# A change to a kernel

A Trainium2 kernel in raw Bass. Each change is traced through the code before it is run; then its result is given, and at the end why.

## The inputs

From the reference program:

~~~python
D_MODEL = 1024
BATCH = 1
SEQ = 256
DEPTH = 2
N_MIXERS = 4
N_META = 16
Q_BLOCK = 128
EPS = 1e-6
POOL_WINDOWS = (2, 4, 8, 16)
N_POOL_GROUPS = len(POOL_WINDOWS)
POOL_GROUP = D_MODEL // N_POOL_GROUPS
N_HEADS = 16
HEAD_DIM = D_MODEL // N_HEADS
MLA_HEADS = 16
MLA_Q_RANK = 384
MLA_KV_RANK = 256
MLA_NOPE = 64
MLA_ROPE = 32
MLA_V = 64
ROPE_THETA = 10000.0
D_FF = ((-(-8 * D_MODEL // 3) + 255) // 256) * 256
DEPTH_2 = 1
GRID_W = 64
CTX_LEN = 256
HEAD_DIM_2 = 64
NA_HEADS = 8
NA_WIDTH = NA_HEADS * HEAD_DIM_2
NA_WIN_H = 8
NA_WIN_W = 16
HY_WIDTH = D_MODEL // 2
HY_ORDER = 2
HY_SHORT = 3
HY_EMB = 33
HY_BANDS = (HY_EMB - 1) // 2
HY_FFN = 64
HY_FAST_DECAY = 0.3
HY_SLOW_DECAY = 1.5
HY_TARGET = 1e-2
HY_FILTER_SCALE = 0.008
HY_PROJ = (HY_ORDER + 1) * HY_WIDTH
FFN_HIDDEN = -(-(8 * D_MODEL) // (3 * 256)) * 256
N_MOD = 6
RMS_EPS = 1e-6
NEG_INF = -1e30
IN_WIDTH = 3 * NA_WIDTH + HY_PROJ + 2 * D_MODEL
_drawn_inputs = setup_inputs
def setup_inputs(seed=0):
    out = dict(first_inputs(seed))
    for name, value in second_inputs(seed + 1).items():
        if name != "x":
            out[name + "_2"] = value
    return out
def setup_inputs(seed=0):
    import zlib
    import numpy as np
    out = dict(_drawn_inputs(seed))
    spreads = {}
    factors = {'norm_mix': 2.685,
     'norm_ffn': 3.273,
     'pool_scale': 3.194,
     'final_norm': 2.719,
     'norm1_g_2': 8.0,
     'norm2_g_2': 31.6,
     'na_rpb_2': 64.0,
     'hy_conv_b_2': 8.0,
     'hy_sin_freq_2': 8.0,
     'final_g_2': 7.871}
    for name, (base, spread) in spreads.items():
        noise = np.random.default_rng([zlib.crc32(name.encode()), seed]).standard_normal(out[name].shape)
        drawn = base * np.exp(spread * noise) if base else spread * noise
        out[name] = __import__('jax').numpy.asarray(drawn.astype(out[name].dtype))
    for name, factor in factors.items():
        out[name] = (out[name] * factor).astype(out[name].dtype)
    return out
~~~

## The kernel

This version passes the check below. Parts that the changes do not touch are left out, as marked.

~~~python
from contextlib import ExitStack
import numpy as np
import concourse.bass as bass
from concourse import mybir
ACT = mybir.ActivationFunctionType
ALU = mybir.AluOpType
F32 = mybir.dt.float32
F32R = mybir.dt.float32r
# ... lines 9 to 14 stand in the diff
        self.sem, self.n, self.at = sem, 0, {}
class Issued:
    def __init__(self, inst):
        self.inst = inst
    def then_inc(self, signal, *moments, by=1):
        signal.n += by
        for m in moments:
            if self.inst is None:
                assert m not in signal.at, m
                signal.at[m] = signal.n
            assert signal.at[m] == signal.n, m
        if self.inst is not None:
            self.inst.then_inc(signal.sem, by)
class Engine:
    def __init__(self, e=None):
        self.e, self.seen, self.loaded = e, {}, None
        self.next_half, self.over, self.spent = 0, set(), 0
    def wait_ge(self, signal, moment):
        if self.e is None:
            return
        value = signal.at[moment]
        if self.seen.get(id(signal), 0) < value:
            self.e.wait_ge(signal.sem, value)
            self.seen[id(signal)] = value
    def table(self, name):
        if self.loaded != name:
            self.loaded = name
            if self.e is not None:
                self.e.preload_act_table_set(name)
    def act(self, out, src, func, **kw):
        return Issued(self.e and self.e.activation(out, src, func, **kw))
    def tt(self, out, a, b, op):
        return Issued(self.e and self.e.tensor_tensor(out, a, b, op))
    def stt(self, out, in0, scalar, in1, op0, op1):
        return Issued(self.e and self.e.scalar_tensor_tensor(out=out, in0=in0, scalar=scalar, in1=in1, op0=op0, op1=op1))
    def ts(self, out, src, s1, s2, op0, op1=None):
        if op1 is None:
# ... lines 52 to 76 left out
D, DT, T1, TR, M0 = 1024, 8, 272, 256, 16
FT = 22
# ... lines 79 to 86 left out
class Stream:
# ... lines 88 to 133 left out
    def slots(self):
        first, last = self.half_of(("gate", 0)), self.half_of(("out", 0))
        order = list(range(6))
        self.slot, self.before, holds = {}, {}, {}
        self.freed5 = None
        for h in range(self.halves):
# ... lines 140 to 146 left out
            if h == 11:
                todo.append(("w3", 0))
            if h == 29:
                todo.append(("w3", 1))
            for x in todo:
                s = order.pop(0)
                order.append(s)
                self.slot[x], self.before[x] = s, holds.get(s)
                holds[s] = x
    def raws(self):
        ahead = {}
        for n in range(1, 9):
            ahead.setdefault(1 + (4 + 2 * n) + 2, []).append(("ada", n))
        for d in range(7):
            ahead.setdefault(23 + (22 * (d + 1) + 15) // 16 + 1, []).append(("ada", 9 + d))
        for j in range(8):
            ahead.setdefault(50 + (2 + 2 * j) + 2, []).append(("ada", 16 + j))
        ahead.setdefault(6, []).append(("w3", 0))
        ahead.setdefault(15, []).append(("w3", 1))
        self.loads = [(("w", 0), 0), (("w", 1), 1), (("w", 2), 2), (("dft0", 0), 0), (("w", 3), 3), (("ada", 0), 4)]
        k = 0
        for c in range(4, self.halves // 2):
            for x in ahead.get(c, []) + [("w", c)]:
                self.loads.append((x, (1, 0, 2)[k % 3]))
                k += 1
        self.raw, self.raw_before, holds = {}, {}, {}
        for x, s in self.loads:
            self.raw[x], self.raw_before[x] = s, holds.get(s)
            holds[s] = x
class Kernel:
    def __init__(self, nc, ins, out):
        self.nc, self.ins, self.out = nc, ins, out
        self.ctx = ExitStack()
        self.S = {n: Signal(self.ctx.enter_context(nc.semaphore(n))) for n in SIGNALS}
        self.W = Stream()
        self.names = 0
        self.kd = nc.dram_tensor("spectra", [2, 128, 2048], F32, kind="Internal").ap()
        self.memory()
    def at(self, name, off, cols, dt=F32, parts=128):
        self.names += 1
# ... lines 187 to 199 stand in the diff
        self.sb_end = nc.sbuf_usable_end - self.sb0
        o = 0
        def put(name, cols, dt=F32, parts=128):
            nonlocal o
            t = self.at(name, o, cols, dt, parts)
            o += 4 * cols
            return t
        self.cst = self.cols = put("cst", 384)
        self.ident = self.cst[:, NCOLS:NCOLS + 128]
        self.identb = put("identb", 128, BF16)
        self.ones = put("ones", 128)
        self.mod = put("mod", 96)
        self.csil = put("csil", DT * 32)
        self.R = [put(f"r{i}", T1) for i in range(2)]
# ... lines 214 to 226 stand in the diff
        put = self.area(self.w0, self.sb_end)
# ... lines 228 to 234 stand in the diff
        self.memory_filters()
        self.memory_sb()
        self.memory_context()
        self.memory_second()
        self.memory_tail()
    def hidden(self, n):
        return (self.at("hh", self.h0, FT * n, F32R), self.at("hl", self.h0 + 4 * FT * n, FT * n, F32R))
    def memory_start(self):
        put = self.area(self.h0, self.w0)
        self.xtok = [put(f"xt{j}", 1024, F32, ROWS[j]) for j in range(3)]
        self.al = [self.at(f"al{j}", self.h0 + 4096 * j, 1024, F32R, ROWS[j]) for j in range(3)]
        self.ah = [put(f"ah{j}", 1024, F32R, ROWS[j]) for j in range(3)]
        self.sqt = [put(f"sqt{j}", 1024, F32, ROWS[j]) for j in range(2)]
        self.band = put("band", 12 * T1, F32R, 96)
        self.H = [self.hidden(T1), self.hidden(TR), self.hidden(TR)]
    def memory_filters(self):
        put = self.area(self.w1, self.w_tail)
        mlp = self.area(self.w1, self.w1 + 16384)
        self.fz = mlp("fz", 384, parts=64)
# ... lines 254 to 260 stand in the diff
        self.tf, self.tg = put("tf", 512), put("tg", 512)
        self.evs, self.odd = [put(f"ev{i}", 512) for i in (0, 1)], put("odd", 512)
    def col(self, name, i=0, n=1):
        c = COLS[name] + i
        return self.cols[:, c:c + n]
    def xs(self, n, t0=0, w=None):
        w = w or n
        return ([self.XH[:, d * n + t0:d * n + t0 + w] for d in range(DT)],
                [self.XL[:, d * n + t0:d * n + t0 + w] for d in range(DT)])
    def x_tile(self, d, t0, n):
        return self.X[:, d * T1 + t0:d * T1 + t0 + n]
    def sync_load(self, D, x):
        kind, n = x
        slot = self.W.raw[x]
        before = self.W.raw_before[x]
        if before is not None:
            b = before[1]
            if before[0] == "w":
                for h in (2 * b, 2 * b + 1):
                    D.wait_ge(self.low_signal(h), ("half", h))
            elif before[0] == "ada":
                D.wait_ge(self.S["ada_p"], ("mm", b))
            elif before[0] == "dft0":
                D.wait_ge(self.S["filt_g"], ("tabs",))
            else:
                D.wait_ge(self.S["w_lo_pool"], ("w3", b))
        if slot == 3:
            D.wait_ge(self.S["pooled"], ("pooled", 7))
        src = {"w": lambda: self.ins["w"][n], "ada": lambda: self.ins["ada"][n], "dft0": lambda: self.ins["dft0"],
               "w3": lambda: self.ins["w3"][n]}[kind]()
        t = self.raw[slot]
        D.dma(t[:, :src.shape[-1]], src).then_inc(self.S[f"raw{slot}"], x, by=16)
    def on_pool(self, h):
        g = self.W.half_of(("gate", 0))
        return h < 2 or (g <= h < g + 16 and (h - g) % 3 == 2)
    def low_signal(self, h):
        return self.S["w_lo_pool" if self.on_pool(h) else "w_lo"]
    def half_spent(self, E, use):
        b = self.W.before[use]
        if b is None:
# ... lines 301 to 305 left out
        else:
            E.wait_ge(self.S["hy_v"], ("ml", 3))
# ... lines 308 to 321 left out
    def casts(self, A, spent):
        W = self.W
        while A.next_half < W.halves:
            b = W.before[("half", A.next_half)]
            if b is not None and not (b[1] < spent if b[0] == "half" else b in A.over):
# ... lines 327 to 331 left out
        s = self.W.slot[use]
        E.wait_ge(self.S["w_hi"], use)
        E.tt(self.wl[s][:, :], src, self.wh[s][:, :].bitcast(F32), ALU.subtract).then_inc(signal, use)
    def rests(self, V, spent, late=False):
        W = self.W
        if late:
            V.spent, spent = spent, V.spent
        V.spent = max(V.spent, spent)
        while V.next_half < W.halves:
            b = W.before[("half", V.next_half)]
            if b is not None and not (b[1] < spent if b[0] == "half" else b in V.over):
                break
            h = V.next_half
            if not self.on_pool(h):
                self.rest(V, ("half", h), self.S["w_lo"])
            V.next_half += 1
    def project(self, P, name, out, xh, xl, tile, lo=0, hi=None):
        W = self.W
        total = W.tiles[name]
        hi = total if hi is None else hi
        for t in range(lo, hi):
            i = W.base[name] + t
            h, c = i // 8, slice(128 * (i % 8), 128 * (i % 8) + 128)
            s = W.slot[("half", h)]
            P.wait_ge(self.low_signal(h), ("half", h))
            if tile is not None:
                P.wait_ge(*tile(t))
            P.mm(out, self.wh[s][:, c], xh[t], t == 0, False)
            P.mm(out, self.wl[s][:, c], xh[t], False, False)
            o = P.mm(out, self.wh[s][:, c], xl[t], False, t == total - 1)
            moments = []
            if i % 8 == 7:
                moments.append(("half", h))
            if t == total - 1:
                moments.append(name)
            if moments:
                o.then_inc(self.S["proj"], *moments)
# ... lines 369 to 381 stand in the diff
        self.mask = area("mask", 136, BF16)
        self.us = [area(f"u{i}", T1) for i in range(4)]
        self.cs = [area(f"c{i}", T1) for i in range(3)]
# ... lines 385 to 399 stand in the diff
        self.VH, self.VL = put("vvh", 2048, F32R), put("vvl", 2048, F32R)
        self.Z, self.G1, self.G2 = put("z", 1024), put("g1", 1024), put("g2", 1024)
        self.cmask, self.skew = put("cmask", 256), [put("skew0", 384)]
        w = self.area(self.w0 + 12 * T1, self.w1)
        self.rope, self.tmp = w("rope", 640), [w(f"tmp{i}", 256) for i in range(3)]
        w = self.area(self.w1, self.sb_end)
        self.nat = [(w(f"nath{i}", 512, F32R), w(f"natl{i}", 512, F32R)) for i in range(2)]
        self.QQ = [tuple(w(f"q{n}{i}", 256, F32R) for n in ("uh", "ul", "rh", "rl")) for i in range(2)]
        self.nat.append((w("nath2", 512, F32R), w("natl2", 512, F32R)))
# ... lines 409 to 415 stand in the diff
        self.vhv = self.VH[:, :].rearrange("p (k c) -> p k c", k=4)
        self.vlv = self.VL[:, :].rearrange("p (k c) -> p k c", k=4)
    def memory_tail(self):
        hb = self.area(self.h0, self.w0)
        self.SA, self.SH = hb("sgna", 2048), hb("sghy", 2048)
        self.KS = [hb(f"ks{i}", 2048) for i in range(2)]
        hb("skip", 3072)
        self.ab = [hb("ab0", 512)]
        x = self.area(self.w0 + 12 * T1, self.w1)
        self.ab += [x(f"ab{i}", 512) for i in (1, 2, 3)]
        for i, k in enumerate((5, 11)):
# ... lines 427 to 438 stand in the diff
        self.emptied[bank] = emptied
        return self.ps[bank]
    def next_bank(self, P, name, emptied):
        b = self.banks[self.ring % len(self.banks)]
        self.ring += 1
        self.bank[name] = b
        return self.claim(P, b, emptied)
    def norm_square(self, A, N, d, t0, n, prev, table=None):
        S, x = self.S, self.x_tile(d, t0, n)
        if table:
            A.table(table)
        A.wait_ge(S["x_add"], (N, d))
        if d == 0:
            if prev:
                A.wait_ge(S["norm_p"], ("sum", prev))
            A.act(self.acc[:, :n], x, ACT.Square).then_inc(S["norm_a"], ("sq", N, d))
        else:
            if d > 2:
                A.wait_ge(S["norm_g"], ("acc", N, d - 2))
            A.act(self.sq[d % 2][:, :n], x, ACT.Square).then_inc(S["norm_a"], ("sq", N, d))
    def norm_acc(self, G, N, d, n):
        S = self.S
        G.wait_ge(S["norm_a"], ("sq", N, d))
        if d > 1:
            G.wait_ge(S["norm_g"], ("acc", N, d - 1))
        G.tt(self.acc[:, :n], self.acc[:, :n], self.sq[d % 2][:, :n], ALU.add).then_inc(S["norm_g"], ("acc", N, d))
    def norm_sum(self, P, N, n):
        S = self.S
        ps = self.claim(P, 7, (S["norm_v"], ("u", N)))[:, :n]
        P.wait_ge(S["st_v"], ("ones",))
        P.wait_ge(S["norm_g"], ("acc", N, 6))
        P.mm(ps, self.ones[:, :], self.acc[:, :n], True, False)
        P.wait_ge(S["norm_a"], ("sq", N, 7))
        P.mm(ps, self.ones[:, :], self.sq[1][:, :n], False, True).then_inc(S["norm_p"], ("sum", N))
    def rsqrt_act(self, A, N, ps, n, prev):
        S, (a, b, c) = self.S, self.rt
# ... lines 475 to 482 left out
        S, (a, b, c) = self.S, self.rt
# ... lines 484 to 501 left out
    def add_x(self, V, N, d, t0, n, src, name, scale=None):
        S, x = self.S, self.x_tile(d, t0, n)
        V.wait_ge(S["proj"], name)
        if scale is None:
# ... lines 506 to 509 left out
        S = self.S
# ... lines 511 to 518 left out
        S = self.S
# ... lines 520 to 540 left out
        S, s = self.S, slice(d * T1, (d + 1) * T1)
# ... lines 542 to 545 left out
        S, sm, X = self.S, self.small, self.X
# ... lines 547 to 624 left out
    def start_act(self, A):
        S, sm = self.S, self.small
# ... lines 627 to 666 left out
        def odd(d):
# ... lines 668 to 672 left out
        high(3), high(4), high(5), sq(0), even(0), high(6), sq(1), gained(1), high(7), odd(1), sq(2), even(2)
        A.wait_ge(S["raw0"], ("dft0", 0))
        A.act(self.tb[0][:, :], self.raw[0][:, :512], ACT.Copy).then_inc(S["filt_a"], ("tabs",))
        sq(3), gained(3), sq(4), odd(3), even(4), sq(5), gained(5), sq(6), even(6), odd(5)
        self.one_cast(A)
        sq(7), gained(7), odd(7)
# ... lines 679 to 683 left out
        S = self.S
# ... lines 685 to 711 left out
        S, name = self.S, ("up", L, f, i)
# ... lines 713 to 717 left out
            tile = lambda t: (S["norm_g" if t % 2 else "norm_v"], ("xl", "f0", t))
        self.project(P, name, self.ps[self.bank[name]][:, :n], xh, xl, tile, lo, hi)
    def up_act(self, A, L, n, f, between=None):
        S, (g, u, hf) = self.S, self.fr[f % 2]
# ... lines 722 to 730 left out
    def up_dve(self, V, L, N, R, n, f, between=None):
        S, (g, u, hf) = self.S, self.fr[f % 2]
        if f > 1:
            V.wait_ge(S["ffn_v"], ("hl", L, f - 2))
# ... lines 735 to 751 left out
        V.tt(self.H[L][1][:, s], hf[:, :n], self.H[L][0][:, s].bitcast(F32), ALU.subtract).then_inc(
            S["ffn_v"], ("hl", L, f))
    def down_group(self, P, L, N, n, d):
        S, name = self.S, ("down", L, d)
        b = self.next_bank(P, name, (S["x_add"], (N, d)))
        hh, hl = [[t[:, f * n:(f + 1) * n] for f in range(FT)] for t in self.H[L]]
        self.project(P, name, b[:, :n], hh, hl, lambda f: (S["ffn_v"], ("hl", L, f)))
# ... lines 759 to 788 left out
        S = self.S
# ... lines 790 to 842 left out
        S = self.S
# ... lines 844 to 857 left out
        S = self.S
# ... lines 859 to 866 left out
        S, arg, tt, kk = self.S, self.farg, self.ftt, self.fkk
# ... lines 868 to 887 left out
    def mlp_act(self, A, layer):
        S = self.S
# ... lines 890 to 894 left out
        if layer:
            A.wait_ge(S["filt_a"], ("hid", 1))
            A.act(self.hst[0:64, :], self.hid[:, :], ACT.Copy).then_inc(S["filt_a"], ("hst",))
    def mlp_rest(self, V):
        S = self.S
        V.wait_ge(S["filt_a"], ("hst",))
        V.tt(self.hst[64:128, :], self.hid[:, :], self.hst[0:64, :].bitcast(F32), ALU.subtract).then_inc(
            S["filt_v"], ("hst",))
    def taps_pe(self, P, n, tt):
        S, W = self.S, self.W
        s = W.slot[("w3", n)]
        P.wait_ge(S["filt_v"], ("hst",))
        P.wait_ge(S["w_lo_pool"], ("w3", n))
        for dr in (0, 1):
            bank = self.claim(P, 3 + dr, (S["filt_v"], ("tg" if dr else "tf", n, tt)))
            c = slice(512 * dr, 512 * (dr + 1))
            t = self.hst[:, 128 * tt:128 * (tt + 1)]
# ... lines 912 to 914 left out
    def taps_dve(self, V, n, tt):
        S, dc, c = self.S, self.decay[:, 512 * tt:512 * (tt + 1)], COLS["hy_m"] + tt
        before = (n, 0) if tt else (n - 1, 1)
# ... lines 918 to 923 left out
        V.stt(self.tg[:, :], self.ps[4][:, :], self.cols[:, c:c + 1], dc, ALU.mult, ALU.mult).then_inc(
# ... lines 925 to 930 left out
    def taps_pool(self, G, n, tt):
        S, ev, (hs, hl, ds, dl) = self.S, self.evs[tt], self.hsd
# ... lines 933 to 942 left out
        G.tt(hl[:, s], ev[:, :], hs[:, s].bitcast(F32), ALU.subtract).then_inc(S["filt_g"], ("hl", n, tt))
# ... lines 944 to 946 left out
    def taps_act(self, A, n, tt):
        S, (hs, hl, ds, dl) = self.S, self.hsd
# ... lines 949 to 955 left out
    def spectra_pe(self, P, n, i):
        S = self.S
# ... lines 958 to 960 left out
        for par in (0, 1):
            bank = self.claim(P, 3 + par, (S["filt_a"], ("odd", n, i)) if par else (S["filt_v"], ("sp", n, i, 1)))
# ... lines 963 to 966 left out
    def spectra_act(self, A, n, i):
        S = self.S
# ... lines 969 to 971 left out
        A.act(self.odd[:, :], self.ps[4][:, :], ACT.Copy).then_inc(S["filt_a"], ("odd", n, i))
    def spectra_dve(self, V, n, i):
        S = self.S
        V.wait_ge(S["filt_a"], ("odd", n, i))
        V.wait_ge(S["filt_g"], ("dl", n, 1))
        for m in (0, 1):
            if i:
                V.wait_ge(S[f"st_kd{m}"], ("kd", n, 0))
            V.tt(self.evs[m][:, :], self.ps[3][:, :], self.odd[:, :], ALU.subtract if m else ALU.add).then_inc(
                S["filt_v"], ("sp", n, i, m))
    def spectra_pool(self, G, n, i):
        S = self.S
# ... lines 984 to 988 left out
        S, k = self.S, n % 8
# ... lines 990 to 999 left out
        S = self.S
# ... lines 1001 to 1005 left out
        S = self.S
# ... lines 1007 to 1011 left out
    def ada_dve(self, V, j):
        S, cb = self.S, COLS["b_ada"] + 16 * j
        V.wait_ge(S["ada_p"], ("tr", j))
        for i in (0, 1):
            V.tt(self.mod[:, 48 * i + 16 * j:48 * i + 16 * j + 16].rearrange("p (g t) -> p g t", g=4),
                 self.ps[5][:, :].rearrange("p (t g c) -> p g t c", t=4, g=4)[:, :, :, i:i + 1].rearrange(
                     "p g t o -> p g (t o)"),
                 self.cols[:, cb:cb + 16].rearrange("p (g t) -> p g t", g=4), ALU.add).then_inc(
# ... lines 1020 to 1031 left out
        S, f = self.S, self.vf[p % 2]
# ... lines 1033 to 1042 left out
    def scores_pe(self, P, p, h, qt):
        S = self.S
        (qh, ql), (kh, kl) = self.sq_[p % 2], self.sk_[p % 2]
# ... lines 1046 to 1051 left out
        P.wait_ge(S["sb_v"], ("kl", p))
        P.wait_ge(S["sb_v"], ("ql", p, h))
        P.mm(b[:, :n], qh[:, c], kh[:, :n], True, False)
        P.mm(b[:, :n], qh[:, c], kl[:, :n], False, False)
        P.mm(b[:, :n], ql[:, c], kh[:, :n], False, False)
        P.mm(b[:, c0:w], self.identb[:, :], self.mask[:, :w - c0], False, True).then_inc(S["sb_p"], ("s", p, h, qt))
    def turns_pe(self, P, p, h, qt):
        S, a = self.S, self.as_[2 * h + qt]
        if qt == 0:
            self.claim(P, 5 + h, (S["sb_v"], ("atl", p, h)))
# ... lines 1062 to 1064 left out
        P.wait_ge(S["sb_a"], ("at", p, h, qt))
# ... lines 1066 to 1072 left out
    def out_pe(self, P, p):
        S, out = self.S, self.ps[7][:, 256:512]
        vh, vl, th, tl = self.sv[p % 2]
        tah, tal = self.stail[p % 2]
        P.wait_ge(S["sb_v"], ("vl", p))
        P.wait_ge(S["sb_v"], ("wtl", p, 1))
        P.wait_ge(S["sb_v"], ("ttl", p))
        for h in (0, 1):
            ah, al = self.sat[(2 * p + h) % 3]
            P.wait_ge(S["sb_v"], ("atl", p, h))
            for t in (0, 1):
                c = slice(256, 512) if t == 0 else slice(0, 256)
                w = slice(192 * t + 64 * h, 192 * t + 64 * h + 128)
                P.mm(out, vh[:, w], ah[:, c], h + t == 0, False)
                P.mm(out, vh[:, w], al[:, c], False, False)
                P.mm(out, vl[:, w], ah[:, c], False, False)
# ... lines 1089 to 1092 left out
        S = self.S
# ... lines 1094 to 1153 left out
    def sb_pool(self, G):
        S = self.S
# ... lines 1156 to 1164 left out
        for s in self.sat:
            for t in s:
                G.memset(t[:, 0:128].bitcast(F32), 0.0)
        for s in self.sv:
# ... lines 1169 to 1173 left out
    def sb_act(self, A):
        S, W = self.S, self.W
# ... lines 1176 to 1182 left out
        def kh(p):
# ... lines 1184 to 1186 left out
            A.act(self.sk_[p % 2][0][:, :], self.kf[p % 2][:, :], ACT.Copy).then_inc(S["sb_a"], ("kh", p))
        def vh(p):
            h, _, th, _ = self.sv[p % 2]
# ... lines 1190 to 1194 left out
            A.act(self.pad(h), b[0:120, 0:256].rearrange("p (t k c) -> p t k c", t=2, k=2), ACT.Copy).then_inc(
                S["sb_a"], ("vh", p))
# ... lines 1197 to 1222 left out
        def weights(p, h, qt):
# ... lines 1224 to 1230 left out
            A.act(self.as_[i][:, :w], self.cs[(4 * p + i) % 3][:, :w], ACT.Exp).then_inc(S["sb_a"], ("at", p, h, qt))
        def ath(p, h):
# ... lines 1233 to 1236 left out
            A.act(self.sat[(2 * p + h) % 3][0][:, 128:512], self.ps[5 + h][0:120, 128:512], ACT.Copy).then_inc(
                S["sb_a"], ("ath", p, h))
# ... lines 1239 to 1248 left out
        for p in (0, 1):
            qh(p, 0), qh(p, 1), kh(p)
            self.casts(A, W.spent(("k", p)))
        for p in range(8):
            if p == 7:
                vh(7)
# ... lines 1255 to 1257 left out
            if p < 7:
                vh(p)
# ... lines 1260 to 1270 left out
            ath(p, 0)
            weights(p, 1, 1)
            if p < 6:
                self.casts(A, W.spent(("k", p + 2)))
                kh(p + 2)
            ath(p, 1)
# ... lines 1277 to 1290 left out
    def sb_dve(self, V):
        S, W, R = self.S, self.W, self.R[0]
# ... lines 1293 to 1305 left out
        def kvf(k, p):
            f = (self.kf if k == "k" else self.vf)[p % 2]
            if p > 1:
                V.wait_ge(*((S["sb_v"], ("kl", p - 2)) if k == "k" else (S["sb_p"], ("vt", p - 2))))
# ... lines 1310 to 1312 left out
        def kl(p):
            h, l = self.sk_[p % 2]
            V.wait_ge(S["sb_v"], ("kf", p))
            V.wait_ge(S["sb_a"], ("kh", p))
            V.tt(l[:, :], self.kf[p % 2][:, :], h[:, :].bitcast(F32), ALU.subtract).then_inc(S["sb_v"], ("kl", p))
        def vl(p):
            h, l, th, tl = self.sv[p % 2]
            b = self.ps[self.bank[("vt", p)]]
            V.wait_ge(S["sb_a"], ("wth", p, 1))
            V.tt(self.pad(l), b[0:120, 0:256].rearrange("p (t k c) -> p t k c", t=2, k=2), self.pad(h).bitcast(F32),
                 ALU.subtract).then_inc(S["sb_v"], ("vl", p))
# ... lines 1324 to 1334 left out
        def later(p, h, qt):
            _, c, l = part(p, h, qt)
            k = 4 * p + 2 * h + qt - 3
            if k >= 0:
                V.wait_ge(S["sb_a"], ("at", k // 4, k // 2 % 2, k % 2))
# ... lines 1340 to 1345 left out
        def atl(p, h):
            ah, al = self.sat[(2 * p + h) % 3]
            V.wait_ge(S["sb_a"], ("ath", p, h))
            V.tt(al[:, 128:512], self.ps[5 + h][0:120, 128:512], ah[:, 128:512].bitcast(F32), ALU.subtract).then_inc(
                S["sb_v"], ("atl", p, h))
# ... lines 1351 to 1360 left out
        for p in (0, 1):
            qf(p), kvf("k", p), ql(p, 0), ql(p, 1), kl(p)
# ... lines 1363 to 1365 left out
        for p in range(8):
            if p == 7:
                vl(7)
            soft(p, 0, 0), soft(p, 0, 1), later(p, 0, 0), later(p, 0, 1), kept(p, 0, 0), kept(p, 0, 1)
            if p < 7:
                vl(p)
# ... lines 1372 to 1385 left out
            atl(p, 0)
            if p < 6:
                kl(p + 2)
            if p < 7:
                kvf("v", p + 1)
            atl(p, 1)
# ... lines 1392 to 1402 left out
    def layer1_pe(self, P):
        S = self.S
# ... lines 1405 to 1421 left out
        for d in range(DT):
            self.down_group(P, 1, "x", TR, d)
            if d == 0:
                ps = self.claim(P, 6, (S["norm_v"], ("u", "ctx")))
                P.wait_ge(S["ctx_g"], ("acc", 7))
                P.mm(ps[:, :TR], self.ones[:, :], self.cacc[:, :], True, True).then_inc(S["norm_p"], ("sum", "ctx"))
    def last_sums_pe(self, P):
        S = self.S
        self.norm_sum(P, "x", TR)
        ps = self.claim(P, 5, (S["norm_v"], ("m",)))[:, :TR]
        P.wait_ge(S["norm_g"], ("acc2", 6))
        P.mm(ps, self.ones[:, :], self.acc2[:, :], True, False)
        P.wait_ge(S["norm_a"], ("sq2", 7))
        P.mm(ps, self.ones[:, :], self.sqx[1][:, :], False, True).then_inc(S["norm_p"], ("sum2",))
    def layer1_act(self, A):
        S, W = self.S, self.W
# ... lines 1438 to 1453 left out
    def twice_square(self, A, d):
        S, x = self.S, self.x_tile(d, M0, TR)
        if d > 2:
            A.wait_ge(S["norm_g"], ("acc2", d - 2))
        A.act(self.sqx[d % 2][:, :] if d else self.acc2[:, :], x, ACT.Square, scale=self.col("final", d)).then_inc(
            S["norm_a"], ("sq2", d))
    def ctx_square(self, A, d):
        S = self.S
# ... lines 1462 to 1465 left out
        A.act((self.csq if d else self.cacc)[:, :], self.ctxf[:, TR * d:TR * (d + 1)], ACT.Square).then_inc(
            S["ctx_a"], ("sq", d))
    def ctx_hi(self, A, d):
        S = self.S
        A.wait_ge(S["ada_v"], ("mod", 2, 1))
        A.wait_ge(S["ctx_v"], ("t", d))
        A.act(self.CH[:, TR * d:TR * (d + 1)], self.ctmp[d % 2][:, :], ACT.Identity,
              bias=self.mod[:, 48 + d:49 + d]).then_inc(S["ctx_a"], ("hi", d))
    def ctx_dve(self, V, d):
        S = self.S
        s, t = slice(TR * d, TR * (d + 1)), self.ctmp[d % 2]
# ... lines 1477 to 1480 left out
        V.stt(t[:, :], self.ctxf[:, s], self.small[:, 8 + d:9 + d], self.crc[:, :], ALU.mult, ALU.mult).then_inc(
            S["ctx_v"], ("t", d))
    def ctx_lo(self, V, d):
        S, s = self.S, slice(TR * d, TR * (d + 1))
        V.wait_ge(S["ctx_a"], ("hi", d))
        V.stt(self.CL[:, s], self.ctmp[d % 2][:, :], self.mod[:, 48 + d:49 + d], self.CH[:, s].bitcast(F32), ALU.add,
              ALU.subtract).then_inc(S["ctx_v"], ("lo", d))
    def layer1_dve(self, V):
        S, W = self.S, self.W
# ... lines 1490 to 1494 left out
        self.rsqrt_dve(V, "ctx", self.crc, self.ps[6][:, :TR], TR)
# ... lines 1496 to 1503 left out
        m, R = self.acc2[:, :], self.R[0][:, :TR]
# ... lines 1505 to 1510 left out
        S, m, s = self.S, self.mod, self.small
# ... lines 1512 to 1516 left out
    def layer1_pool(self, G):
        S = self.S
        for d in range(1, 8):
# ... lines 1520 to 1522 left out
            G.tt(self.cacc[:, :], self.cacc[:, :], self.csq[:, :], ALU.add).then_inc(S["ctx_g"], ("acc", d))
        for d in range(1, 7):
            self.norm_acc(G, "x", d, TR)
            G.wait_ge(S["norm_a"], ("sq2", d))
            if d > 1:
                G.wait_ge(S["norm_g"], ("acc2", d - 1))
            G.tt(self.acc2[:, :], self.acc2[:, :], self.sqx[d % 2][:, :], ALU.add).then_inc(S["norm_g"], ("acc2", d))
    def ctx_tiles(self):
        return ([t[:, TR * d:TR * (d + 1)] for d in range(DT)] for t in (self.CH, self.CL))
    def key_ctx_pe(self, P, k):
        S, W = self.S, self.W
        s = W.slot[("half", W.half_of(("nk", k)))]
        b = self.next_bank(P, ("kc", k), (S["na_v"], ("kcl", k)))[:, :TR]
        ch, cl = self.ctx_tiles()
        P.wait_ge(S["w_lo"], ("half", W.half_of(("nk", k))))
        P.wait_ge(S["ctx_v"], ("lo", 7))
        for t in range(8):
            c = slice(128 * t, 128 * (t + 1))
            P.mm(b, self.wh[s][:, c], ch[t], t == 0, False)
            P.mm(b, self.wl[s][:, c], ch[t], False, False)
            o = P.mm(b, self.wh[s][:, c], cl[t], False, t == 7)
# ... lines 1544 to 1549 left out
        S = self.S
# ... lines 1551 to 1557 left out
    def value_pe(self, P, c, side):
        S, W = self.S, self.W
# ... lines 1560 to 1563 left out
        for tt in (0, 1):
            i = 2 * side + tt
            bank = self.claim(P, 3 + i, (S["na_v"], ("vl", i))) if c == 0 else self.ps[3 + i]
# ... lines 1567 to 1586 left out
        S, t = self.S, self.tmp[3 + c % 2]
# ... lines 1588 to 1592 left out
        S, kk = self.S, 4 * p + 2 * h + qt
# ... lines 1594 to 1605 left out
    def na_turn(self, P, p, h, qt):
        S, kk, hd = self.S, 4 * p + 2 * h + qt, 2 * p + h
        if qt == 0:
            self.claim(P, 5, (S["na_v"], ("atl", hd, 0)))
            self.claim(P, 6, (S["na_v"], ("atl", hd, 1)))
# ... lines 1611 to 1615 left out
    def na_av(self, P, hd):
        S = self.S
        out = self.claim(P, 7, (S["na_v"], ("ol", hd)))[0:64, 0:256]
        vc = slice(64 * hd, 64 * (hd + 1))
        P.wait_ge(S["na_v"], ("vl", 3))
        for i in (0, 1):
            ah, al = self.nat[(2 * hd + i) % 3]
            P.wait_ge(S["na_v"], ("atl", hd, i))
# ... lines 1624 to 1673 left out
    def second_act(self, A):
        S, W = self.S, self.W
# ... lines 1676 to 1696 left out
        def vh(i):
            A.wait_ge(*((S["proj"], ("half", first + 7)) if i == 1 else (S["na_p"], ("v", i))))
            A.act(self.vhv[:, i, :], self.ps[3 + i][:, :], ACT.Copy).then_inc(S["na_a"], ("vh", i))
# ... lines 1700 to 1737 left out
        def ath(hd, i):
# ... lines 1739 to 1743 left out
            A.act(self.nat[(2 * hd + i) % 3][0][:, :], self.ps[5 + i][:, :], ACT.Copy).then_inc(
                S["na_a"], ("ath", hd, i))
        def oh(hd):
            p, h = hd // 2, hd % 2
            A.wait_ge(S["na_p"], ("av", hd))
            A.act(self.NH[64 * h:64 * h + 64, 256 * p:256 * (p + 1)], self.ps[7][0:64, 0:256], ACT.Copy).then_inc(
# ... lines 1750 to 1752 left out
        self.rsqrt_act(A, "x2", self.acc2[:, :], TR, "x")
# ... lines 1754 to 1764 left out
        vh(2), vh(3), vh(0), vh(1)
        self.casts(A, first + 8)
        for p in range(4):
            qf(p), quh(p, 0), quh(p, 1)
            self.casts(A, W.spent(("nq", p)))
            if p:
# ... lines 1771 to 1773 left out
                ath(2 * p - 1, 0), ath(2 * p - 1, 1)
# ... lines 1775 to 1789 left out
            ath(2 * p, 0), ath(2 * p, 1)
# ... lines 1791 to 1794 left out
        ath(7, 0), ath(7, 1)
        self.gate_act(A, 1)
        oh(7)
    def second_dve(self, V):
        S, W, X = self.S, self.W, self.X
# ... lines 1800 to 1841 left out
        def vl(i):
            V.wait_ge(S["na_a"], ("vh", i))
            V.tt(self.vlv[:, i, :], self.ps[3 + i][:, :], self.vhv[:, i, :].bitcast(F32), ALU.subtract).then_inc(
                S["na_v"], ("vl", i))
# ... lines 1846 to 1879 left out
        def atl(hd, i):
            ah, al = self.nat[(2 * hd + i) % 3]
            V.wait_ge(S["na_a"], ("ath", hd, i))
            V.tt(al[:, :], self.ps[5 + i][:, :], ah[:, :].bitcast(F32), ALU.subtract).then_inc(
                S["na_v"], ("atl", hd, i))
        def ol(hd):
            s, c = slice(64 * (hd % 2), 64 * (hd % 2) + 64), slice(256 * (hd // 2), 256 * (hd // 2 + 1))
            V.wait_ge(S["na_a"], ("oh", hd))
            V.tt(self.NL[s, c], self.ps[7][0:64, 0:256], self.NH[s, c].bitcast(F32), ALU.subtract).then_inc(
# ... lines 1889 to 1893 left out
        self.rsqrt_dve(V, "x2", self.R[1], self.acc2[:, :], TR)
# ... lines 1895 to 1909 left out
        vl(2), vl(3), vl(0), vl(1)
        self.rests(V, first + 8)
        for p in range(4):
# ... lines 1913 to 1919 left out
            if p:
                atl(2 * p - 1, 0), atl(2 * p - 1, 1)
# ... lines 1922 to 1932 left out
            atl(2 * p, 0), atl(2 * p, 1), shares(4 * p + 2)
# ... lines 1934 to 1936 left out
        ol(6), atl(7, 0), atl(7, 1)
        self.rests(V, W.spent(("gate", 1)))
        ol(7)
    def second_pool(self, G):
        S = self.S
# ... lines 1942 to 1944 left out
        for hd in (0, 1):
            G.dma(self.skew[hd][:, :], self.ins["rpb"][hd]).then_inc(S[f"ld_skew{hd}"], ("head", hd), by=16)
# ... lines 1947 to 1952 left out
        for kk in range(16):
# ... lines 1954 to 1957 left out
            G.tt(self.BB[kk % 3][:, 0:256], self.skew[hd % 2][:, go:go + 256], self.cmask[:, :], ALU.add).then_inc(
                S["na_g"], ("b", kk))
            if kk % 2 and hd < 6:
                G.wait_ge(S["na_g"], ("b", kk))
                G.dma(self.skew[hd % 2][:, :], self.ins["rpb"][hd + 2]).then_inc(
# ... lines 1963 to 1979 left out
    def z_hi(self, A, n, half):
        S = self.S
# ... lines 1982 to 1986 left out
        A.act(self.zv(self.ZS[half][0]), self.z_part(half), ACT.Copy).then_inc(S["hy_a"], ("zh", n, half))
    def z_lo(self, V, n, half):
        S = self.S
        if n:
            V.wait_ge(S["hy_v"], ("z1", half))
        V.wait_ge(S["hy_a"], ("zh", n, half))
        zh, zl = self.ZS[half]
        V.tt(self.zv(zl), self.z_part(half), self.zv(zh).bitcast(F32), ALU.subtract).then_inc(
            S["hy_v"], ("zl", n, half))
    def z_next(self, V, half):
        S = self.S
# ... lines 1998 to 2008 left out
    def fwd_pe(self, P, n, half):
        S = self.S
        zh, zl = self.ZS[half]
        P.wait_ge(S["hy_v"], ("tabs",))
        P.wait_ge(S["hy_v"], ("zl", n, half))
        for par in (0, 1):
# ... lines 2015 to 2017 left out
            for i in (0, 1):
                w = slice(256 * i + 128 * par, 256 * i + 128 * (par + 1))
                out = bank[:, 256 * i:256 * (i + 1)]
                P.mm(out, self.FH[:, w], zh[:, zc], True, False)
                P.mm(out, self.FL[:, w], zh[:, zc], False, False)
                o = P.mm(out, self.FH[:, w], zl[:, zc], False, True)
            o.then_inc(S["hy_p"], ("fwd", n, half, par))
    def fwd_act(self, A, n, half):
        S = self.S
# ... lines 2027 to 2036 left out
        S = self.S
# ... lines 2038 to 2055 left out
        S = self.S
# ... lines 2057 to 2067 left out
        S = self.S
# ... lines 2069 to 2081 left out
        S = self.S
# ... lines 2083 to 2092 left out
        S = self.S
# ... lines 2094 to 2106 left out
        S = self.S
# ... lines 2108 to 2112 left out
        S, t = self.S, self.ab[(4, 2)[half]]
# ... lines 2114 to 2121 left out
        S, t, c = self.S, self.ab[(5, 3)[half]], slice(512 * half, 512 * (half + 1))
# ... lines 2123 to 2128 left out
        S, c = self.S, slice(512 * half, 512 * (half + 1))
# ... lines 2130 to 2132 left out
        S, c = self.S, slice(512 * half, 512 * (half + 1))
# ... lines 2134 to 2139 left out
    def nao_pe(self, P, d):
        b = self.next_bank(P, ("nao", d), (self.S["hy_v"], ("mna", d)))
        self.project(P, ("nao", d), b[:, :TR], self.four(self.NH), self.four(self.NL),
# ... lines 2143 to 2147 left out
    def out_proj_pe(self, P, d, lo=0, hi=None):
        if lo == 0:
            self.next_bank(P, ("out", d), (self.S["x_add"], ("mod", d)))
        self.project(P, ("out", d), self.ps[self.bank[("out", d)]][:, :TR], self.four(self.MH), self.four(self.ML),
                     lambda t: (self.S["hy_v"], ("ml", t)), lo, hi)
# ... lines 2153 to 2184 left out
    def tail_act(self, A):
        S, W = self.S, self.W
# ... lines 2187 to 2220 left out
        for d in range(DT):
# ... lines 2222 to 2226 left out
            A.act(self.MH[:, s], self.ab[(4 + d) % 8][:, :256], ACT.Copy).then_inc(S["hy_a"], ("mh", d))
# ... lines 2228 to 2235 left out
    def tail_dve(self, V):
        S, W = self.S, self.W
# ... lines 2238 to 2277 left out
        def lower(d):
            s = slice(256 * d, 256 * (d + 1))
            V.wait_ge(S["hy_a"], ("mh", d))
            V.tt(self.ML[:, s], self.ab[(4 + d) % 8][:, :256], self.MH[:, s].bitcast(F32), ALU.subtract).then_inc(
                S["hy_v"], ("ml", d))
# ... lines 2283 to 2300 left out
        S, W = self.S, self.W
# ... lines 2302 to 2353 left out
        S, W = self.S, self.W
# ... lines 2355 to 2378 left out
    def last_dve(self, V):
        S, W, R, n = self.S, self.W, self.R[1], TR
        for f in range(FT):
            g, u, hf = self.fr[f % 2]
            for i, (t, key) in enumerate(((g, "g"), (u, "u"))):
                if f > 1:
                    V.wait_ge(S["ffn_v"], ("hl", 2, f - 2))
# ... lines 2386 to 2398 left out
            V.tt(self.H[2][1][:, s], hf[:, :n], self.H[2][0][:, s].bitcast(F32), ALU.subtract).then_inc(
                S["ffn_v"], ("hl", 2, f))
# ... lines 2401 to 2409 left out
        S, x = self.S, self.x_tile(d, M0, TR)
# ... lines 2411 to 2419 left out
        S = self.S
# ... lines 2421 to 2427 left out
    def sync_program(self, D):
        S = self.S
# ... lines 2430 to 2434 left out
        for x, slot in self.W.loads[3:]:
# ... lines 2436 to 2440 left out
            if x == ("w", 58):
                D.wait_ge(S["proj"], ("sbo", 7))
                D.dma(self.ctxf[:, :], self.ins["ctx"]).then_inc(S["ld_ctx"], ("load",), by=16)
# ... lines 2444 to 2490 left out
def tables(w1, w2):
# ... lines 2492 to 2498 left out
    d["fz"] = np.concatenate([np.pad(z.T, ((0, 31), (0, 0))), np.pad(w1, ((0, 31), (0, 0))), w2], 1)
# ... lines 2500 to 2523 left out
def lay_out(a):
# ... lines 2525 to 2528 left out
    cols = [col8(f("norm_mix")[0]), col8(f("norm_mix")[1]), col8(f("norm_ffn")[0]), col8(f("norm_ffn")[1]),
# ... lines 2530 to 2539 left out
    d["cst"] = np.concatenate(cols + [np.eye(128, dtype=np.float32), np.tile(ratio, (128, 1))], 1)
# ... lines 2541 to 2548 left out
    w.append(ffn_chunks(f("ffn_w_gate")[0], f("ffn_w_up")[0], f("ffn_w_down")[0]))
# ... lines 2550 to 2554 left out
    order.append(v[7])
    w.append(chunks(np.concatenate(order)))
    w.append(chunks(flat_tiles(f("sb_w_o")[0])))
    w.append(ffn_chunks(f("ffn_w_gate")[1], f("ffn_w_up")[1], f("ffn_w_down")[1]))
    wi = f("w_in_2")[0]
    t = tiles(wi)
    w.append(chunks(t[4:8].reshape(-1, 128, 128)))
    w.append(wi[:, 1024:1536].reshape(2, 4, 128, 512).transpose(0, 2, 1, 3).reshape(2, 128, 2048))
# ... lines 2563 to 2565 left out
    w.append(chunks(np.concatenate(order)))
    w.append(chunks(t[24:40].reshape(-1, 128, 128)))
    w += [chunks(flat_tiles(f(n)[0])) for n in ("w_na_o_2", "w_hy_o_2")]
    w.append(chunks(flat_tiles(f("w_out_2")[0])))
    w.append(ffn_chunks(f("ffn_w1_2")[0], f("ffn_w3_2")[0], f("ffn_w2_2")[0]))
# ... lines 2571 to 2577 left out
    skew = np.stack([pad[:, :, 63 - cq:127 - cq] for cq in range(64)], 1)
    d["rpb"] = np.concatenate([skew[:, :, 5:11], skew[:, :, 4:10]], 1).reshape(8, 128, 384)
# ... lines 2580 to 2595 left out
~~~

## The check

Each version is built for the chip and then run in the instruction-level simulator with its race detector on. The run must end, and the outputs must be finite and agree with the reference within bounds. A version can fail by a data race, a semaphore race, a deadlock, NaN or inf, wrong values, a read of memory that it has not written, or a refusal by the build. The simulator fills memory that was never written with NaN and refuses most reads of bytes that still belong to an earlier tile. The race detector takes semaphore waits and drains, with what follows from them, as order. Queue order serves between TensorE's matmuls and transposes, except in the row-tile case below; on another engine it does not order a compute instruction's write after an earlier compute instruction's read, whatever the distance. It also counts as data races, when nothing orders them, two engines on one PSUM bank and 32-partition quadrant, reads included; two matmuls from different row tiles of one tiling mode into one bank and quadrant; and two Pool instructions in which different Q7 cores both read or both write the same 16 partitions, the cores being counted from each operand's start partition. A wait on an engine's compute instruction covers its earlier compute instructions. Most reads of SBUF or PSUM bytes last written under another tensor's name are refused, padding included.

## Change 1, to the kernel above

~~~diff
--- before.py
+++ after.py
@@ -9,6 +9,7 @@
 BF16 = mybir.dt.bfloat16
 LNEXP, SILU, EXPT = "natural_log_exp_and_others", "silu_and_others", "exp_and_others"
 WARM = 20
+STILL, MOVING = 0, 1
 TWO_PI = 6.283185307179586
 class Signal:
     def __init__(self, sem):
@@ -187,13 +188,18 @@
         return self.nc.alloc_sbuf_tensor_at(f"{name}_{self.names}", [parts, cols], dt, offset=self.sb0 + off)
     def area(self, start, end):
         o = start
-        def put(name, cols, dt=F32, parts=128):
+        def put(name, cols, dt=F32, parts=128, line=None):
             nonlocal o
+            if line is not None:
+                o = self.line(o, line)
             t = self.at(name, o, cols, dt, parts)
             o += 4 * cols
             assert o <= end, (name, o, end)
             return t
         return put
+    def line(self, off, odd):
+        a = (self.sb0 + off + 63) // 64
+        return 64 * (a + (a % 2 != odd)) - self.sb0
     def memory(self):
         nc = self.nc
         self.sb0 = (nc.sbuf_base + 31) // 32 * 32
@@ -214,13 +220,14 @@
         self.rt = [put(f"rt{i}", T1) for i in range(3)]
         self.small = put("small", 128)
         self.X = put("x", DT * T1)
+        o = self.line(o, MOVING)
         self.XH = put("xh", DT * T1, F32R)
         self.XL = put("xl", DT * T1, F32R)
         self.raw = [put(f"raw{i}", 2048) for i in range(3)]
-        self.wh_off = o
+        self.wh_off = o = self.line(o, STILL)
         self.wh = [put(f"wh{i}", 1024, F32R) for i in range(6)]
         self.wl = [put(f"wl{i}", 1024, F32R) for i in range(6)]
-        self.h0 = o
+        self.h0 = o = self.line(o, MOVING)
         self.w0 = o + 2 * FT * T1 * 4
         self.raw += [self.at(f"spare{i}", self.h0 + 4 * T1 * (11 + FT * i), 2048) for i in (0, 1)]
         self.ps = [self.ctx.enter_context(nc.psum_tensor(f"ps{i}", [128, 512], F32)) for i in range(8)]
@@ -228,7 +235,7 @@
         self.sq = [put(f"sq{i}", T1) for i in range(2)]
         self.acc = put("acc", T1)
         self.fr = [tuple(put(f"f{n}{i}", T1) for n in "guh") for i in range(2)]
-        self.w1 = self.w0 + 9 * 4 * T1
+        self.w1 = self.line(self.w0 + 9 * 4 * T1, STILL)
         self.w_tail = (self.sb_end - 2048) // 32 * 32
         self.adat = self.at("adat", self.w_tail, 512)
         self.memory_start()
@@ -254,7 +261,7 @@
         self.farg, self.ftt, self.fkk = [mlp(n, 256, parts=64) for n in ("arg", "tt", "kk")]
         self.hid = mlp("hid", 256, parts=64)
         self.hsd = [put(f"hsd{i}", 1024, F32R) for i in range(4)]
-        self.hst = put("hst", 256, F32R)
+        self.hst = put("hst", 256, F32R, line=MOVING)
         self.tb = [put(f"tb{n}", 512, F32R) for n in "hl"]
         self.decay = put("decay", 1024)
         self.bb = put("bb", 512, parts=1)
@@ -369,13 +376,13 @@
     def memory_sb(self):
         put = self.area(self.h0, self.w0)
         self.OH, self.OL = put("oh", 8 * TR, F32R), put("ol", 8 * TR, F32R)
-        self.sat = [(put(f"ath{i}", 512, F32R, 120), put(f"atl{i}", 512, F32R, 120)) for i in range(3)]
+        self.sat = [(put(f"ath{i}", 512, F32R, 120, STILL), put(f"atl{i}", 512, F32R, 120)) for i in range(3)]
         self.stail = [(put(f"tth{i}", TR, F32R, 64), put(f"ttl{i}", TR, F32R, 64)) for i in range(2)]
-        self.sv = [(put(f"vh{i}", 384, F32R, 120), put(f"vl{i}", 384, F32R, 120),
+        self.sv = [(put(f"vh{i}", 384, F32R, 120, MOVING), put(f"vl{i}", 384, F32R, 120),
                     put(f"wth{i}", 128, F32R, 64), put(f"wtl{i}", 128, F32R, 64)) for i in range(2)]
         area = self.area(self.w1, self.sb_end)
         self.sq_ = [(area(f"qh{i}", 2 * TR, F32R), area(f"ql{i}", 2 * TR, F32R)) for i in range(2)]
-        self.sk_ = [(area(f"kh{i}", T1, F32R), area(f"kl{i}", T1, F32R)) for i in range(2)]
+        self.sk_ = [[area(f"k{n}{i}", T1, F32R, line=MOVING) for n in "hl"] for i in range(2)]
         self.qf = [area(f"qf{i}", TR) for i in range(2)]
         self.kf = [area(f"kf{i}", T1) for i in range(2)]
         self.vf = [area(f"vf{i}", T1) for i in range(2)]
@@ -385,15 +392,13 @@
         self.ls = [area(f"l{i}", T1) for i in range(3)]
         self.as_ = [area(f"a{i}", T1) for i in range(4)]
     def memory_context(self):
-        self.CH = self.at("ch", self.w1, 2048, F32R)
-        self.CL = self.at("cl", self.w1 + 8192, 2048, F32R)
-        self.cacc, self.csq = self.at("cacc", self.w1 + 16384, TR), self.at("csq", self.w1 + 17408, TR)
-        self.crc = self.at("crc", self.w1 + 18432, TR)
-        self.ctmp = [self.at(f"ctmp{i}", self.w1 + 19456 + 1024 * i, TR) for i in range(2)]
-        self.ctxf = self.at("ctxf", self.w1 + 21504, 2048)
-        extra = self.area(self.w1 + 29696, self.w_tail)
-        self.acc2 = extra("acc2", TR)
-        self.sqx = [extra(f"sqx{i}", TR) for i in (0, 1)]
+        put = self.area(self.line(self.w1, MOVING), self.w_tail)
+        self.CH, self.CL = put("ch", 2048, F32R), put("cl", 2048, F32R)
+        self.cacc, self.csq, self.crc = [put(n, TR) for n in ("cacc", "csq", "crc")]
+        self.ctmp = [put(f"ctmp{i}", TR) for i in range(2)]
+        self.ctxf = put("ctxf", 2048)
+        self.acc2 = put("acc2", TR)
+        self.sqx = [put(f"sqx{i}", TR) for i in (0, 1)]
     def memory_second(self):
         put = self.area(self.h0, self.w0)
         self.KH, self.KL = put("kkh", 2048, F32R), put("kkl", 2048, F32R)
@@ -409,7 +414,7 @@
         self.SS = [w(f"s{i}", 512) for i in range(3)]
         self.BB = [w(f"b{i}", 512) for i in range(3)]
         self.skew.append(w("skew1", 384))
-        self.NH, self.NL = w("onh", 1024, F32R), w("onl", 1024, F32R)
+        self.NH, self.NL = w("onh", 1024, F32R, line=MOVING), w("onl", 1024, F32R)
         self.tmp += [w(f"tmp{i}", 256) for i in (3, 4)]
         self.khv = self.KH[:, :].rearrange("p (k c) -> p k c", k=4)
         self.klv = self.KL[:, :].rearrange("p (k c) -> p k c", k=4)
@@ -427,12 +432,13 @@
             self.ab += [self.at(f"ab{4 + 2 * i + j}", self.wh_off + 4096 * k + 2048 * j, 512) for j in (0, 1)]
         wa = self.area(self.w1, self.sb_end)
         self.FH, self.FL, self.GH, self.GL = [wa(f"t{i}", 512, F32R) for i in range(4)]
-        self.ZS = [(wa(f"zh{i}", 512, F32R), wa(f"zl{i}", 512, F32R)) for i in range(2)]
+        self.ZS = [(wa(f"zh{i}", 512, F32R, line=MOVING), wa(f"zl{i}", 512, F32R)) for i in range(2)]
         self.YS = [(wa(f"yh{i}", 1024, F32R), wa(f"yl{i}", 1024, F32R)) for i in range(2)]
         self.dft1 = self.at("dft1", self.wh_off + 4096 * 5, 1024)
         self.YH = self.at("hyh", self.h0 + 16384, 1024, F32R)
         self.YL = self.at("hyl", self.h0 + 20480, 1024, F32R)
-        self.MH, self.ML = self.at("mh", self.w1, 2048, F32R), self.at("ml", self.w1 + 8192, 2048, F32R)
+        put = self.area(self.line(self.w1, MOVING), self.sb_end)
+        self.MH, self.ML = put("mh", 2048, F32R), put("ml", 2048, F32R)
     def claim(self, P, bank, emptied):
         if self.emptied[bank] is not None:
             P.wait_ge(*self.emptied[bank])
~~~

### Trace

1. The diff, in order.
- `STILL, MOVING = 0, 1` is new. `put` gains `line=`, and `line(off, odd)` rounds up to a 64-byte line of the chosen parity.
- XH, wh and h0 each get a line; `wh_off` follows.
- `w1` becomes a STILL line.
- `hst` gets MOVING; `sat` STILL; `sv`, each `sk_` half, NH and the `zh` of ZS MOVING.
- The context buffers and MH/ML move from fixed offsets at `w1` to areas starting at `self.line(self.w1, MOVING)`.
- No semaphore, PSUM bank or instruction changes. Only addresses move, so overlays are what to test.

2. Parities. XH+XL+raw is 17408+24576 = 41984 = 656 lines, so `wh` needs +64 to become even. wh+wl is 768 lines, so h0 needs +64 to become odd. The hidden region, 47872 bytes, is 748 lines, so w0 is odd. 9·4·T1 = 9792 is 153 lines, so `w1` is already even and gets no pad. `self.line(self.w1, MOVING)` is therefore exactly w1+64. Offsets below are relative to w1 unless h0 is named.

3. Does everything fit? Up to X: 1536+512+512+384+1024+2176+3264+512+8704 = 18624. Adding 41984 and 49152 gives the old h0 = 109760; w0 = 157632; w1 = 167424. The longest area is memory_second: nat 8192, QQ 8192, nat2 4096, SS 6144, BB 6144, skew1 1536 = 34304 (536 lines, even), so NH gets +64; then NH/NL 8192 and tmp 2048 end at 44608. The end is 212032, plus 128 from step 2, plus the first pad, under 128: at most 212287 above `sb0`. The Trainium skill's SBUF page gives about 208 KiB usable, 212992, leaving about 700 bytes for `sb0`. The exact base is not printed, so nothing here shows a refusal.

4. h0 area in memory_sb: OH/OL 16384; sat at 16448 to 28736; stail to 32832; sv from 32896 to 41088, under 47872. cmask starts at 45056, so no new overlap with cmask. The start buffers, `al{j}` over `xt{j}` included, and the spares keep their offsets relative to h0.

5. Filters: hsd ends at 16384, hst is 16448..17472, tb0 17472..19520, and the last buffer ends at 37952, below `w_tail`. In memory_sb each `sk_` half takes 1152 instead of 1088, so the mask moves from 18944 to 19200. Its 272 bytes lie over tb0 as before.

6. Tail: tables 0..8192; zh0 8256, zl0 10304, zh1 12352, zl1 14400..16448; YS 16448..32832. MH 64..8256 and ML 8256..16448 stop where YS starts. Does zl1 now run into nath2 (16384..18432)? Yes, by 64 bytes. nath2 serves hd 7, i 0, since 14%3 = 2, and PE reads it in `na_av`. The DVE finishes second_dve with `ol(7)`, which waits `S["na_a"], ("oh", hd)`, and `oh` waits `("av", hd)`. Tail writes of zl1 on the DVE therefore follow that read. YS also enters skew1 by 64 bytes, but its data come from fwd products after the last attention head, whose bias had already been made from skew1.

7. tmp3 may reach further into adat than before. `ctx_hi` waits `("mod", 2, 1)`, made from the last ada group's transposes, so that user of adat is finished before the second block. The suspicion closes for the data that feed the mod.

8. Context buffers. From 64: CH/CL to 16448; cacc, csq, crc to 19520; ctmp to 21568; ctxf to 29760; acc2 29760..30784; sqx0 30784..31808; sqx1 31808..32832. In the earlier version sqx1 ended at 32768, exactly where skew1 begins: 8192+8192+4096+6144+6144 = 32768. No pad precedes `self.skew.append(w("skew1", 384))`, so skew1 is still 32768..34304. The last 64 bytes of sqx1 (columns 240..255) are now the first 16 columns of skew1.

9. Are the uses ordered? In layer1_pool the last trip, d = 6, waits `S["norm_a"], ("sq2", 6)` and reads `self.sqx[0]`. Pool never waits for `("sq2", 7)` there. Its next printed work is second_pool: `G.dma(self.skew[hd][:, :], self.ins["rpb"][hd])` for hd 0 and 1, and hd 1 writes skew1.
On ACT, `twice_square(A, 7)` writes `self.sqx[1]` after waiting only for `("acc2", 5)`. On PE, last_sums_pe reads `self.sqx[1][:, :]` after `("sq2", 7)`.
Nothing printed places the DMA after that write or that read. `("sum2",)` would be the ordering moment, and no printed Pool line waits on it.
The Trainium skill's architecture overview says engines run in parallel and synchronize only through semaphores, so the DMA write is free against both accesses.

10. Could lines 1942 to 1944 contain a wait that covers this? They are left out. The old layout did not need one: skew1 adjoined the context area without touching it, and cmask (45056) starts where H[1] ends (2·22·256·4 = 45056), so both could be loaded before the last sums. A wait on the down projection would not suffice either, because PE reads sqx1 after those groups.

11. The same shift puts acc2's tail over BB2 (30720..30784). acc2 previously overlaid BB1 in full, and Pool writes BB1 at kk = 1 before BB2 at kk = 2, so the guard for BB1 comes first. CL's tail meets nath2, but ACT writes nath2 first at `ath(1, 0)`, after the QQ writes at p = 0 that already lay over CL. Both close.

12. Weighing. Space and the other overlays close or are not decided. The one new overlap without a printed ordering line is sqx1 against skew1: a DMA queued from Pool against the ACT write for d = 7 and the PE read of it. The detector should report that as a data race before any value comparison. The remaining doubt is a wait in the three unseen lines, or one that Pool met earlier in an unseen place.

Verdict before the run: it fails with a data race (chance of passing: 30 in 100).

### Result

The version failed with a data race.

~~~text
RaceCondition: Single-core race (core 0)
WRITE(skew1_172_220) without proper synchronization with prior op WRITE(sqx1_138_186) which is Activation instruction #599, but this WRITE is only synchronized with Activation instructions through #594. The current op is SDMA packets on SWDGE queue 0 (qPoolDynamic) engines 0,1,2,3,4,5,6,7,8,9,10,11,12,13,14,15 (#18 on engine 0).
Prior Instruction I-10296 : ACT Activation wait:S[norm_g]>=32 out=[dt.float32@sqx1_138_186_set:[[256, 128], [1, 256]]] in=[dt.float32@x_12_60_set+1920:[[2176, 128], [1, 256]], 0, dt.float32@cst_1_49_set+47:[[384, 128], [1, 1]], 0] func=ActivationFunctionType.Square  update:S[norm_a]++1
Current Instruction I-13906 :  PL DMACopy out=[dt.float32@skew1_172_220_set:[[384, 128], [1, 384]]] in=[dt.float32@rpb_set+49152:[[384, 128], [1, 384]]] queue=qPoolDynamic mode=Copy oob_is_err=True cce_op=AluOpType.bypass single_packet=False ant_dge_precooked=False  update:S[ld_skew1]+=16
~~~

## Trying a fix

Steps 8 and 9 found it: the queued DMA writes skew1_172_220 while ordered after Activation only through #594; #599 wrote sqx1_138_186. Separation must come from addresses. Starting SS on an odd line moves SS, BB and skew1 64 bytes, also clearing step 11's acc2 overlap.

~~~diff
--- before.py
+++ after.py
@@ -412,5 +412,5 @@
         self.QQ = [tuple(w(f"q{n}{i}", 256, F32R) for n in ("uh", "ul", "rh", "rl")) for i in range(2)]
         self.nat.append((w("nath2", 512, F32R), w("natl2", 512, F32R)))
-        self.SS = [w(f"s{i}", 512) for i in range(3)]
+        self.SS = [w(f"s{i}", 512, line=MOVING) for i in range(3)]
         self.BB = [w(f"b{i}", 512) for i in range(3)]
         self.skew.append(w("skew1", 384))
~~~

SS starts at 20544, BB at 26688 and skew1 at 32832, where sqx1 ends. Later SS slots need no pad. skew1 ends at 34368, already odd, so NH keeps its place and the total stays 44608. The context buffers from cacc on, and YS, regain their old relation to SS, BB and skew1. The remaining risk is an overlay of CL, MH or zl1 by 64 bytes that an unseen line uses, first reached after this race. Chance of passing: 84 in 100.

The patched version failed with a data race.

~~~text
RaceCondition: Single-core race (core 0)
WRITE(nath2_164_212) without proper synchronization with prior op WRITE(zl1_197_245) which is DVE instruction #942, but this WRITE is only synchronized with DVE instructions through #940.
Prior Instruction I-13047 : DVE TensorTensor wait:S[hy_a]>=22 out=[dt.float32r@zl1_197_245_set:[[512, 128], [1, 512]]] in=[dt.float32@z_143_191_set+256:[[1024, 128], [512, 2], [1, 256]], dt.float32@zh1_196_244_set:[[512, 128], [1, 512]]] op=AluOpType.subtract  update:S[hy_v]++1
Current Instruction I-10549 : ACT Activation wait:S[na_p]>=54 out=[dt.float32r@nath2_164_212_set:[[512, 128], [1, 512]]] in=[dt.float32@ps5_set:[[512, 128], [1, 512]], 0, 1, 0] func=ActivationFunctionType.Copy  update:S[na_a]++1
~~~

### A second try, on top of the first

The skew1 race is gone; another that it hid shows. ACT's write of nath2_164_212 is ordered after DVE only through #940, while DVE #942 wrote zl1_197_245. From w1, four tables fill 0..8192; MOVING puts zh0 at 8256, so zl1 spans 14400..16448. nath2 spans 16384..18432, so they share 64 bytes; before the change zl1 ended at 16384. Step 6 named this overlap but wrongly put zl1's write after ol(7): DVE makes it earlier, likely in left-out lines, before an ACT copy in ath. A wait could not help, since both contents are live. Addresses must separate them: nath2 on an odd line starts at 16448. The nat slots got no line in the change; this pair now has odd lines, where slots 0 and 1 keep even ones.

~~~diff
--- before.py
+++ after.py
@@ -411,5 +411,5 @@
         self.nat = [(w(f"nath{i}", 512, F32R), w(f"natl{i}", 512, F32R)) for i in range(2)]
         self.QQ = [tuple(w(f"q{n}{i}", 256, F32R) for n in ("uh", "ul", "rh", "rl")) for i in range(2)]
-        self.nat.append((w("nath2", 512, F32R), w("natl2", 512, F32R)))
+        self.nat.append((w("nath2", 512, F32R, line=MOVING), w("natl2", 512, F32R)))
         self.SS = [w(f"s{i}", 512, line=MOVING) for i in range(3)]
         self.BB = [w(f"b{i}", 512) for i in range(3)]
~~~

nath2 spans 16448..18496 and natl2 ends at 20544, already odd, so SS, BB, skew1 and NH stay where the last run had them and the total stays 44608. The last 64 bytes of zl1, and of CL, fall in a gap. From 16448 on, the context buffers and YS regain their old relation to the second block. The doubt left is MH, whose tiles now cross the table borders by 64 bytes in a tail not yet reached. Chance of passing: 82 in 100.

The patched version passed the check.

The last run confirms that separate addresses remove both races and fit; it was not run on a chip. The patch cures the fault and adds no order. It gives up even lines for `nath2` and `natl2`; the SS `line=MOVING` now adds no pad. "Separation must come from addresses" is too strong: a Pool wait on `("sum2",)` before the `skew1` DMA would also have ordered it after both accesses of `sqx1`. "A wait could not help" is too strong as well: `z_lo` moved behind a wait on `("av", 7)` could also serve. Placing it in left-out lines was a guess.

## Why change 1 failed

The rule that decides the case is in the Trainium skill's architecture overview: unsynced access to the same memory is a real hazard. Before the change the addresses protected both pairs of buffers, which met without touching, so no wait was needed.

The second fault falls under the same rule, with one addition. In-place instructions apart, two buffers may share bytes only if, at each change from one to the other, the new one's first write of each shared byte is ordered after the old one's last use of that byte before the change. The last printed call of a program, `ol(7)`, orders only what is issued after it. Had `z_lo` followed it, the chain `atl`, `av`, `oh`, `ol` for head 7 would have ordered the two writes. The reported race shows that it did not.

On a chip the DMA could overwrite squares before PE's sum reads them, or the square could overwrite `skew1`'s bias values. That is not run.

The trace in hindsight. The forecast was right. Steps 8 and 9 decided it. Step 6 computed the 64 bytes that `zl1` shares with `nath2` but closed them wrongly: the write of `zl1` is not ordered after `ol(7)`, and the second run reports that race. Step 12's "The one new overlap without a printed ordering line" therefore misses at least this one.

Step 11's reason for closing `acc2` against `BB2` does not hold: the old `acc2` (29696..30720) lay only over the upper half of `BB1` (28672..30720), and the printed Pool write fills only columns 0:256, 28672..29696, so no guard for that write is shown to cover `acc2`. Step 10's doubt is settled: the unseen lines 1942 to 1944 order nothing after Activation #594. The PE read of `sqx1` that step 9 also names is not in the message.

Step 3 left the unknown base open; the version built and ran, so space sufficed. Step 7's overlay of `tmp3` stays in the patched version, which passed. The overlaps of step 11 do not: `nath2` now starts at 16448, where CL ends, and `BB2` at 30784, where `acc2` ends.

To carry over. When an alignment pad shifts one of several areas laid over the same bytes, recompute every buffer's end against the start of the buffers in the other areas. Where two that only touched now overlap, look for an order, by a wait or a chain of waits, that puts the new write after the last access of the old buffer, and do not take a write as late because its stage comes later unless the line that issues it is shown.
